# A change to a kernel

A Trainium2 kernel in Tile. Each change is traced through the code before it is run; then its result is given, and at the end why.

## The inputs

From the reference program:

~~~python
D_MODEL = 2048
BATCH = 1
SEQ = 256
DEPTH = 1
CHUNK = 64
Q_BLOCK = 128
EPS = 1e-6
ROPE_THETA = 10000.0
RET_HEADS = 8
RET_QK_DIM = 128
RET_V_DIM = 256
RET_QK_W = RET_HEADS * RET_QK_DIM
RET_V_W = RET_HEADS * RET_V_DIM
MLA_HEADS = 16
Q_LORA = 512
KV_LORA = 512
QK_NOPE = 128
QK_ROPE = 64
V_HEAD = 128
MLA_QK_DIM = QK_NOPE + QK_ROPE
MLA_V_W = MLA_HEADS * V_HEAD
D_FF = 4 * D_MODEL
IN_SPLITS = (RET_QK_W, RET_QK_W, RET_V_W, RET_V_W, Q_LORA, KV_LORA, QK_ROPE, D_MODEL, D_MODEL)
N_IN = sum(IN_SPLITS)
kernel_name = "hybrid_retention_mla_gated_encoder"
_drawn_inputs = setup_inputs
def setup_inputs(seed: int = 0) -> dict:
    key = jax.random.key(seed)
    ks = jax.random.split(key, 20)
    f32 = jnp.float32
    def nrm(k, shape, fan_in):
        return jax.random.normal(k, shape, f32) * (fan_in ** -0.5)
    def gain(k, shape):
        return 1.0 + 0.02 * jax.random.normal(k, shape, f32)
    x = jax.random.normal(ks[0], (BATCH, SEQ, D_MODEL), f32)
    start = jax.random.randint(ks[1], (BATCH, 1), 0, 4096, dtype=jnp.int32)
    positions = (start + jnp.arange(SEQ, dtype=jnp.int32)[None, :]).astype(jnp.int32)
    return {
        "x": x,
        "positions": positions,
        "norm_mix_g": gain(ks[2], (DEPTH, D_MODEL)),
        "w_in": nrm(ks[3], (DEPTH, D_MODEL, N_IN), D_MODEL),
        "ret_norm_g": gain(ks[4], (DEPTH, RET_V_W)),
        "w_ret_o": nrm(ks[5], (DEPTH, RET_V_W, D_MODEL), RET_V_W),
        "q_a_norm_g": gain(ks[6], (DEPTH, Q_LORA)),
        "w_q_b": nrm(ks[7], (DEPTH, Q_LORA, MLA_HEADS * MLA_QK_DIM), Q_LORA),
        "kv_a_norm_g": gain(ks[8], (DEPTH, KV_LORA)),
        "w_kv_b": nrm(ks[9], (DEPTH, KV_LORA, MLA_HEADS * (QK_NOPE + V_HEAD)), KV_LORA),
        "w_mla_o": nrm(ks[10], (DEPTH, MLA_V_W, D_MODEL), MLA_V_W),
        "w_out": nrm(ks[11], (DEPTH, D_MODEL, D_MODEL), D_MODEL),
        "norm_mlp_g": gain(ks[12], (DEPTH, D_MODEL)),
        "w_up": nrm(ks[13], (DEPTH, D_MODEL, D_FF), D_MODEL),
        "w_down": nrm(ks[14], (DEPTH, D_FF, D_MODEL), D_FF),
        "norm_f_g": gain(ks[15], (D_MODEL,)),
    }
def setup_inputs(seed=0):
    import zlib
    import numpy as np
    out = dict(_drawn_inputs(seed))
    spreads = {}
    factors = {'norm_mix_g': 3.887,
     'ret_norm_g': 22.912,
     'q_a_norm_g': 24.533,
     'kv_a_norm_g': 26.908,
     'norm_mlp_g': 12.366,
     'norm_f_g': 20.905}
    for name, (base, spread) in spreads.items():
        noise = np.random.default_rng([zlib.crc32(name.encode()), seed]).standard_normal(out[name].shape)
        drawn = base * np.exp(spread * noise) if base else spread * noise
        out[name] = __import__('jax').numpy.asarray(drawn.astype(out[name].dtype))
    for name, factor in factors.items():
        out[name] = (out[name] * factor).astype(out[name].dtype)
    return out
~~~

## The kernel

This version passes the check below. Parts that the changes do not touch are left out, as marked.

~~~python
import itertools
import math
from contextlib import ExitStack
import numpy as np
import concourse.bass as bass
import concourse.bacc as bacc
import concourse.tile as tile
from concourse import mybir
from concourse._compat import with_exitstack
from concourse.bass_utils import run_bass_kernel_spmd
F32 = mybir.dt.float32
F32R = mybir.dt.float32r
BF16 = mybir.dt.bfloat16
I32 = mybir.dt.int32
AF = mybir.ActivationFunctionType
ALU = mybir.AluOpType
P = 128
S = 256
D = 2048
KT = D // P
LORA = 512
LT = LORA // P
RH = 8
MH = 16
CHUNK = 64
DFF = 8192
FT = DFF // P
SU = 3
SJ = KT // 2
ST = SU * 1024 // P
EARLY, LATE = 6, 2
AHEAD = 4
PAIRED = 6
MAKE = 9, 2 * EARLY + 18
SUMS = (4, 7, 10), (0, 1, 2)
MANUAL = {getattr(mybir.EngineType, n) for n in ('Activation', 'DVE', 'PE', 'SP', 'Pool')}
SSF = 68
DP = FT // 2
KP = KT // 2
# ... lines 40 to 50 stand in the diff
EPS = 1e-6
QK_SCALE = float(192.0 ** -0.5)
LOWEST = -3.4e38
WARM = 8
MASKED = -3.0e38
MAGIC = 12582912.0
INV_2PI = float(np.float32(1.0 / (2.0 * math.pi)))
C1 = 6.25
C2 = 17.0 / 512.0
C3 = float(np.float32(2.0 * math.pi - C1 - C2))
PI_F = 3.1415925
V_MIX, V_RET, V_QA, V_KV, V_MLP, V_INV = 0, 16, 32, 36, 40, 56
N_VEC = 60
FIRSTS = 6
XN = (9, 13)
ANGLES = (0,) * 6 + (2,) * 8 + (0, 0)
FILL = 1, 1, 1, 1, 1, 1, 1, 1
LEAD = S + FIRSTS * P
C_ID, C_MASK = 0, 128
N_CONST = 512
def _consts():
    c = np.zeros((P, N_CONST), np.float32)
    c[:, C_ID : C_ID + P] = np.eye(P)
    p = np.arange(P)
    own = np.where(p[None, :] // CHUNK <= p[:, None] // CHUNK, 0.0, MASKED)
    c[:, C_MASK : C_MASK + 128] = own
    c[:, C_MASK + 256 : C_MASK + 384] = own
    return c
def _rope_cols():
    c = np.zeros((P, 4), np.float32)
    p = np.arange(P)
    inv64 = (10000.0 ** (-np.arange(64, dtype=np.float64) / 64)).astype(np.float32)
    inv32 = (10000.0 ** (-np.arange(32, dtype=np.float64) / 32)).astype(np.float32)
    c[:, 0] = np.tile(inv64, 2)
    c[:, 1] = np.tile(inv32, 4)
    c[:, 2] = np.where(p < 64, 1.0, -1.0)
    c[:, 3] = np.where(p % 64 < 32, 1.0, -1.0)
    return c
def _decay():
    lg = np.log(1.0 - 2.0 ** (-5.0 - np.arange(RH)))[None, :, None, None]
    m = np.arange(P)[:, None, None, None]
    n = np.arange(P)[None, None, None, :]
    diag = np.where(
        n // CHUNK < m // CHUNK, 0.0, np.exp(lg * np.abs(n - m))
    )
    diag = np.where(n // CHUNK > m // CHUNK, np.exp(lg * (n - m)), diag)
    off = np.exp(lg * (n + P - m))
    d = np.concatenate([diag, off], axis=2) * 128.0 ** -0.5
    return np.ascontiguousarray(d.reshape(P, RH, 256).astype(np.float32))
@with_exitstack
def block_kernel(ctx: ExitStack, tc: tile.TileContext, A):
    nc = tc.nc
    V, SC, G, PE = nc.vector, nc.scalar, nc.gpsimd, nc.tensor
    act = ctx.enter_context(tc.tile_pool(name="act", bufs=6))
    wp = ctx.enter_context(tc.tile_pool(name="wp", bufs=3))
    cp = ctx.enter_context(tc.tile_pool(name="cp", bufs=1))
    pmm = ctx.enter_context(tc.tile_pool(name="pmm", bufs=4, space=bass.MemoryType.PSUM))
    pat = ctx.enter_context(tc.tile_pool(name="pat", bufs=4, space=bass.MemoryType.PSUM))
    def big(name, dt=F32, shape=(P, KT, S)):
        return act.tile(list(shape), dt, tag="act16", name=name)
    class Pair:
        def __init__(self, name):
            self.t = [big(f"{name}{i}", F32R, (P, KT // 2, 2, S)) for i in range(2)]
        def both(self, k):
            return self.t[k // 8][:, k % 8].rearrange("p j n -> p (j n)")
        def hi(self, k, sl=slice(None)):
            return self.t[k // 8][:, k % 8, 0, sl]
        def lo(self, k, sl=slice(None)):
            return self.t[k // 8][:, k % 8, 1, sl]
        def span(self, k, n):
            b = self.t[k // 8][:, k % 8 : k % 8 + n]
            return b[:, :, 0], b[:, :, 1]
    class Lora:
        def __init__(self, t):
            self.t = t
        def both(self, k):
            return self.t[:, k].rearrange("p j n -> p (j n)")
        def hi(self, k, sl=slice(None)):
            return self.t[:, k, 0, sl]
        def lo(self, k, sl=slice(None)):
# ... lines 131 to 134 left out
        return pat.tile([P, 512], F32, tag="at", name=name)
# ... lines 136 to 138 left out
        dt, bufs = (F32, 5) if kind == "raw" else (F32R, 4)
        return wp.tile(shape, dt, tag=kind, bufs=bufs, name=f"{kind}{uid[0]}")
    def weights(src, shape, into=None):
        raw = wtile("raw", shape)
# ... lines 143 to 160 left out
    def t_unit(out, src, x):
        ws = [weights(src[:, half * HK : (half + 1) * HK], [P, HK, P]) for half in range(2)]
        for half, w in enumerate(ws):
            t_pass1(out, w, x, half * HK, HK, half == 0)
        for half, w in enumerate(ws):
# ... lines 166 to 175 left out
    def n_unit(outs, src, x, k0, nk, start, stop):
        for kh in range(0, nk, 2):
            w = weights(src[:, kh : kh + 2], [P, 2, 512])
            first, last = start and kh == 0, stop and kh == nk - 2
            for t, out in enumerate(outs):
                n_tile(out, w, x, t, k0 + kh, 2, first, last)
# ... lines 182 to 189 left out
    def combine(pair, j, o, pool=None):
        n = o.shape[1]
        if pool:
            x, q = (
                pool.tile([P, n, 2, 2, P], F32, tag=f"mix{i}", bufs=1, name=f"mix{i}{uid[0]}_{j}") for i in range(2)
# ... lines 195 to 197 left out
            x, q = wtile("raw", [P, n, 2, 2, P]), wtile("raw", [P, n, 4, P])
# ... lines 199 to 212 left out
    class Combos:
# ... lines 214 to 217 left out
        def make(self, c):
            if c % 2 == 0:
                self.t.append(big(f"{self.name}{c // 2}", F32R, (P, KT // 4, 2, 4, P)))
# ... lines 221 to 228 left out
    slot = [0]
    env = {}
    def rings(pool, more, sraw, forms, big=None):
        slot[0] = -1
# ... lines 233 to 246 left out
    class Step:
# ... lines 248 to 253 left out
            self.rb = wtile("raw", [P, 2, 512])
# ... lines 255 to 257 left out
                self.ra = wtile("raw", [P, 2, 512])
# ... lines 259 to 262 left out
        def prep(self, part):
            if part == 0:
                V.tensor_tensor(
                    out=self.fa, in0=self.rb[:, 1:].to_broadcast([P, 2, 512]), in1=self.ra, op=ALU.add
                )
                self.middle()
            r = (self.ra, self.fa, self.fb, self.rb[:, :1])[part]
            hi, lo = pair([P, r.shape[1], 512])
            split(hi, lo, r)
            self.ws[part] = hi, lo
            if part == 0:
                V.tensor_tensor(out=self.fb[:, 0], in0=self.fa[:, 0], in1=self.ra[:, 1], op=ALU.add)
                V.tensor_tensor(out=self.fb[:, 1], in0=self.fb[:, 0], in1=self.rb[:, 0], op=ALU.add)
        def middle(self):
            pass
        def mm(self, part):
# ... lines 279 to 283 left out
            first, last = self.j == 0, self.j == SJ - 1
            for f, i, o in PRODUCTS:
                if i == part:
                    ah, al = self.x.get(f, self.j)
                    q = self.qs[f]
                    PE.matmul(q, ah, hi[:, o], start=first, stop=False)
# ... lines 290 to 294 left out
    class Banks:
# ... lines 296 to 312 left out
    class Tokens:
        def __init__(self, pair, j, sets):
            self.pair, self.j, self.sets = pair, j, sets
# ... lines 316 to 318 left out
        mix = prep = cut = load
# ... lines 320 to 322 left out
        def get(self, f):
            if f in Combos.RAW:
                return self.block(*Combos.RAW[f])
            c = self.sets[self.j]
            return c[:, 0, Combos.FORM[f]], c[:, 1, Combos.FORM[f]]
    class Eight:
        def __init__(self, banks, src, h, into=None):
            self.banks, self.src, self.h, self.into, self.raw, self.ws = banks, src, h, into, {}, {}
        def load(self, part):
            if part == self.h.direct:
                self.h.load()
            self.raw[part] = wtile("raw", [P, 2, 512])
            nc.sync.dma_start(self.raw[part], self.src[:, 1:3] if part else self.src[:, 0::3])
        def prep(self, part):
            if part == 0:
                self.h.prep()
            if self.into:
                if part == 0:
                    self.over = big(f"over{uid[0]}", F32R, (P, 2, 2, 2, 512))
                hi, lo = self.over[:, part, 0], self.over[:, part, 1]
            else:
                hi, lo = pair([P, 2, 512])
            split(hi, lo, self.raw.pop(part))
            self.ws[part] = hi, lo
        def add(self, part, t, c):
            hi, lo = self.ws[part]
            i = c if part else 1 - c
            self.banks.add(ROLE[t, c], self.h.block(part, t), (hi[:, i], lo[:, i]))
        def mm(self, part):
            for t in range(2):
                for c in range(2):
                    self.add(part, t, c)
            self.ws.pop(part)
            self.after(part)
        def after(self, part):
            pass
    class Seven(Step):
        def __init__(self, banks, src, h, n, end=None):
            super().__init__(None, src, None, n, None, end)
            self.banks, self.h = banks, h
        def load(self, part):
            if part == 0:
                self.h.load()
            super().load(part)
        def prep(self, part):
            if part == 0:
                self.h.mix()
                self.h.prep()
            super().prep(part)
        def middle(self):
            self.h.cut()
# ... lines 374 to 385 left out
        banks.rest = {(0, 0): q5, (0, 1): e, (1, 0): f, (1, 1): t3}
# ... lines 387 to 394 left out
    later = []
    def soon(n):
        for entry in list(later):
            entry[0] -= 1
            if entry[0] < 0:
                later.remove(entry)
                entry[1]()
    def stream(parts, after):
        loaded = prepped = 0
        for n, (it, h) in enumerate(parts):
# ... lines 405 to 408 left out
            while prepped < min(len(parts), n + ahead + 1):
                parts[prepped][0].prep(parts[prepped][1])
# ... lines 411 to 414 left out
    def product(parts, name, src, x, sets, tmp, at, done, order):
        count = sum(isinstance(p, Seven) for p, h in parts if h == 0)
        for half in range(len(at)):
            banks = Banks(name, half, KP, len(at[half]))
            def end(banks=banks, half=half):
                sums = partial(banks, tmp)
                late = max(at[half]) > KP - 3
                later.extend([d if late else 2 * d + 1, lambda: next(sums)] for d in range(2))
            def last(part, banks=banks, half=half):
                if part:
                    for t in range(2):
                        for c in range(2):
                            later.append([2 * t + c, lambda t=t, c=c: done(banks, t, c, 2 * half + c)])
            s = list(range(len(sets)))[: len(at[half])]
            n = [j for j in order if j not in s]
            for m in range(KP):
                if m in at[half]:
                    j = s.pop(0)
                    st = Seven(banks, src[half, j], Tokens(x, j, sets), count, end if m == max(at[half]) else None)
                    parts += [(st, h) for h in range(4)]
                    count += 1
                else:
                    j = n.pop(0)
                    st = Eight(banks, src[half, j], Tokens(x, j, sets))
# ... lines 439 to 508 left out
    firsts = [(mmps if j < 4 else atps)(f"first{j}") for j in range(FIRSTS)]
# ... lines 510 to 512 left out
    def angles():
        V.tensor_copy(posf, posi)
        yield
        for j, (ang, kk) in enumerate(turned):
# ... lines 517 to 530 left out
    with tc.manual_schedule(engines=MANUAL):
        rows, turning = [], angles()
        def fetch(k):
            t = lead0[:, N_VEC:] if k == 0 else wtile("raw", [P, LEAD])
            d = N_VEC + k * LEAD
            cuts = {0: (-N_VEC, S, S + 3 * P, LEAD), 1: (0, S + 3 * P, LEAD)}.get(k, (0, LEAD))
            for c0, c1 in zip(cuts, cuts[1:]):
                o = N_VEC if k == 0 else 0
                nc.sync.dma_start((lead0 if k == 0 else t)[:, o + c0 : o + c1], A["lead"][:, d + c0 : d + c1])
            rows.append(t)
# ... lines 541 to 546 left out
        for k in range(KT):
            if k > 1:
                fetch(k)
            if k == 4:
                nc.sync.dma_start(posi, A["positions"].partition_broadcast(P))
            elif k == 10:
                nc.sync.dma_start(con, A["con"])
            if k in XN:
                r = XN.index(k)
                nc.sync.dma_start(xn[:, r], A["x"][r * P : (r + 1) * P])
# ... lines 557 to 572 left out
            for _ in range(ANGLES[k]):
                next(turning, None)
# ... lines 575 to 593 left out
    def table(j):
# ... lines 595 to 605 left out
        tabs.append((cos, sin))
# ... lines 607 to 623 left out
    class Turned:
        def __init__(self, u):
            self.u, self.raw, self.ws = u, {}, {}
        def load(self, part):
            self.raw[part] = wtile("raw", [P, HK, P])
            nc.sync.dma_start(self.raw[part], A["w_rqk"][self.u][:, part * HK : (part + 1) * HK])
        def prep(self, part):
            hi, lo = pair([P, HK, P])
            split(hi, lo, self.raw.pop(part))
            self.ws[part] = hi, lo
        def mm(self, part):
# ... lines 635 to 639 left out
            if part:
# ... lines 641 to 644 left out
                if i:
                    later.append([1, lambda: rope(qk[:, :, h], vals.pop(h), *tabs[0], 64)])
    vals = {}
    rv = big("rv", shape=(P, 2, D))
    def tokens(out, act):
        def done(banks, t, c, col):
            o = out[:, t, col * 512 : (col + 1) * 512]
            V.tensor_tensor(out=o, in0=banks.q[ROLE[t, c]], in1=banks.rest[t, c], op=ALU.add)
            later.append([1, lambda: SC.activation(o, o, act, scale=rx[:, t : t + 1])])
        return done
    def run(parts, after=lambda n: None):
        with tc.manual_schedule(engines=MANUAL):
            stream(parts, after)
            while later:
                soon(0)
    def room(name, more, sraw, big=None):
        ctx = ExitStack()
        pool = ctx.enter_context(tc.tile_pool(name=name, bufs=1))
        tmp = pool.tile([P, 4, 512], F32, name=f"{name}sums")
# ... lines 664 to 666 left out
    sums = big("sumsa", shape=(P, 8, 512))
    tmp = sums[:, :4]
    rings(None, 2, False, sums[:, 4:].rearrange("p (a b) n -> p a b n", a=2), spare)
    xs = [xc[:, i] for i in range(3)]
    parts = [(t, h) for t in map(Turned, range(FIRSTS, 2 * RH)) for h in range(2)]
    product(parts, "rv", A["w_rv"], x, xs, tmp, SEVEN["rv"], tokens(rv, AF.Copy), range(KP))
# ... lines 673 to 675 left out
    def gates(banks, t, c, col):
# ... lines 677 to 680 left out
        later.append([1, lambda: SC.activation(o, o, AF.Silu, scale=rx[:, t : t + 1])])
    product(parts, "rg", A["w_rg_s"], x, xs, tmp, SEVEN["rg"], gates, range(KP))
    making = iter([])
    def after(n):
# ... lines 685 to 692 left out
        next(making, None)
# ... lines 694 to 698 left out
    def n_cols(name, src, x, c, between=()):
        pss = [mmps(f"{name}{c}{t}") for t in range(2)]
        todo = iter(between)
        for kq in range(4):
            n_unit(pss, src[4 * c + kq], x, 4 * kq, 4, kq == 0, kq == 3)
            fn = next(todo, None)
# ... lines 705 to 708 left out
    def lora_norm(s, parts):
# ... lines 710 to 715 left out
        for i, (t, c0, ps) in enumerate(parts):
# ... lines 717 to 745 left out
    def compress():
        for t in range(2):
            pkv.append([mmps(f"kv{t}"), mmps(f"kw{t}")])
        for k in range(0, KT, 2):
            for half in range(2):
                w = weights(A["w_ckv"][k // 2, half], [P, 2, 288])
# ... lines 752 to 761 left out
    def queries():
        pcq.extend(atps(f"cq{t}") for t in range(2))
        for k in range(0, KT, 2):
            w = weights(A["w_cq"][k // 2], [P, 2, 512])
# ... lines 766 to 770 left out
            else:
                next(making, None)
# ... lines 773 to 782 left out
    if True:
        preps, sds, ons = {}, {}, {}
        def ret_gates():
            for g in range(2, RH // 2):
                pss = [mmps(f"rg{g}{t}") for t in range(2)]
                for kq in range(4):
                    for kh in range(2):
                        src = A["w_rg"][4 * g - 8 + kq][:, 2 * kh : 2 * kh + 2]
# ... lines 791 to 797 left out
        def ret_prep(h):
# ... lines 799 to 806 left out
            nc.sync.dma_start(dec, A["dec"][:, h])
# ... lines 808 to 829 left out
            on = rp.tile([P, 2, S], F32, tag="on", bufs=3, name=f"on{h}")
# ... lines 831 to 860 left out
        for h in range(RH):
            next(gates, None)
# ... lines 863 to 867 left out
            for _ in range(FILL[h]):
                next(gates, None)
            ret_values(h)
        next(kvs)
        next(kvs)
        ret_out(RH - 2)
        next(kvs)
        next(kvs)
# ... lines 876 to 878 left out
    for _ in range(4):
        next(kvs)
# ... lines 881 to 894 left out
    xs.append(xd[:, 0])
    parts = product([], "gr", A["w_gret"], x, xs, tmp, SEVEN["gr"], tokens(m1, AF.Sigmoid), range(KP))
    def after(n):
# ... lines 898 to 904 left out
        if n >= gm_at + 1:
            next(turning, None)
    product(parts, "yr", A["w_ret_o"], ry, [yc[:, i] for i in range(yc.shape[1])], tmp, SEVEN["yr"], gated, range(KP))
    gm_at = len(parts)
    gm = cc = None
    product(
        parts, "gm", A["w_gmla"], x, xs, tmp, SEVEN["gm"], lambda *a: tokens(gm, AF.Sigmoid)(*a), range(KP)
# ... lines 912 to 917 left out
    with ExitStack() as mctx:
# ... lines 919 to 927 left out
        for j, b in enumerate(sides):
# ... lines 929 to 931 left out
        for j, b in enumerate(sides):
# ... lines 933 to 936 left out
        def mla_scores(h):
# ... lines 938 to 949 left out
            for j, sl in enumerate(parts):
# ... lines 951 to 954 left out
            for j, sl in enumerate(parts):
# ... lines 956 to 960 left out
            for j, sl in enumerate(parts):
# ... lines 962 to 987 left out
        def mla_projections(g):
            j0 = 2 * (g % 2)
            raw = rope_pool.tile([P, 2, S], F32, tag="val", bufs=2, name=f"raw{g}")
            for i, ps in lora_pair(A["w_qpe"][g // 2, :, j0 : j0 + 2], cq, g == 0):
                join(raw[:, i], ps)
                if i:
# ... lines 994 to 996 left out
                    for j, b in enumerate(sides):
# ... lines 998 to 1007 left out
            for jj in range(2):
                js = slice(2 * jj, 2 * jj + 2)
                qh = []
                for i, ps in lora_pair(A["w_qn"][g, :, js], cq, g == jj == 0):
# ... lines 1012 to 1016 left out
                    qh.append((q0[:, :P], qs))
                    yield
                for i, ps in lora_pair(A["w_kn"][g, :, js], ckv, g == jj == 0):
# ... lines 1020 to 1027 left out
            for kh in range(2):
                n_unit(pss, A["w_v"][g, :, 2 * kh : 2 * kh + 2], ckv, 2 * kh, 2, kh == 0, kh == 1)
# ... lines 1030 to 1036 left out
        mob = [Banks("mo", half, KP, n) for half, n in enumerate((0, 4))]
        def mla_out_begin():
            rings(None, 0, False, None)
            todo = itertools.chain(*(combine(my, 2 * i, msets[:, 2 * i : 2 * i + 2]) for i in range(2)))
            for j in range(6):
                d = Eight(mob[0], A["w_mla_o"][0, j], Tokens(my, j, None))
                for part in range(2):
                    d.load(part)
                    d.prep(part)
                    d.mm(part)
                    if 2 * j + part >= MADE:
                        next(todo, None)
# ... lines 1049 to 1055 left out
        def mla_attention(g):
            plan = {}
            slots = SLOTS[g == 3]
            for fn, when in zip((mla_scores, mla_turn, mla_values), slots):
                for i in range(4):
                    plan.setdefault(when[i], []).append((fn, 4 * g + i))
# ... lines 1062 to 1065 left out
        def interleave(a, b):
            for _ in a:
                next(b, None)
# ... lines 1069 to 1084 left out
    def mlp_turn(c, jj, d, ps=atps):
        kt = 4 * c + 2 * jj
        pT = transposed(f"ht{c}{jj}", hn, kt, ps)
        def cut():
            for j in range(2):
                g = vec[:, V_MLP + kt + j : V_MLP + kt + j + 1]
                split(hT.hi(kt + j), hT.lo(kt + j), pT[:, j * S : (j + 1) * S], scale=g)
        later.append([d, cut])
    def merge_turn(c, jj, ps):
        kt = 4 * c + 2 * jj
        pT = transposed(f"mt{c}{jj}", gm, kt, ps)
        later.append([1, lambda: split(*mg.span(kt, 2), pT.rearrange("p (j n) -> p j n", j=2))])
# ... lines 1097 to 1107 left out
    def at(n, fn):
        plan.setdefault(n, []).append(fn)
# ... lines 1110 to 1121 left out
    def summed(c, t, ps):
        h = entry(c, t)
        V.tensor_tensor(out=h, in0=ps, in1=h, op=ALU.add)
        later.append([0, lambda: SC.activation(ps, h, AF.Square, accum_out=ssh[:, t, c : c + 1])])
    class Chunk:
        def __init__(self, c, m, outs):
            self.c, self.m, self.outs = c, m, outs
        def load(self, part):
            self.raw = wtile("raw", [P, 2, 512])
            k = self.m % 2 * 2
            nc.sync.dma_start(self.raw, A["w_out"][4 * self.c + self.m // 2][:, k : k + 2])
        def prep(self, part):
            self.w = pair([P, 2, 512])
            split(*self.w, self.raw)
        def mm(self, part):
            c, m, outs = self.c, self.m, self.outs
            if m == 0:
                outs.extend(atps(f"wo{c}{t}") for t in range(2))
            for t in range(2):
                n_tile(outs[t], self.w, mg, t, 2 * m, 2, m == 0, m == 7)
            if m == 7:
                later.extend([t * (c == 0), lambda t=t: summed(c, t, outs[t])] for t in range(2))
    def over(banks):
        def fn(part):
            if part:
                for i, (t, c) in enumerate(((0, 0), (1, 0), (0, 1), (1, 1))):
                    later.append([i, lambda t=t, c=c: merged(banks, t, c)])
        return fn
    def in_pairs(banks, src, x, seq, used, then, over):
        count, steps = sum(k == 7 for k, _ in seq), 0
        for k, j in seq:
            h = Tokens(x, j, used)
            if k == 7:
                steps += 1
                def end():
                    sums = partial(banks, wsums)
                    later.extend([d, lambda: next(sums)] for d in range(2))
                    then()
                it = Seven(banks, src[j], h, steps - 1, end if steps == count else None)
                parts.extend((it, part) for part in range(4))
            else:
                it = Eight(banks, src[j], h)
                parts.extend((it, part) for part in range(2))
        if over:
            it.after = over
    def mo_half(half, seq):
        used = [msets[:, i] for i in range(4)]
        in_pairs(mob[half], A["w_mla_o"][half], my, seq, used, lambda: None, over(mob[half]))
# ... lines 1170 to 1175 left out
    def chunks(c):
        outs = []
        parts.extend((Chunk(c, m, outs), 0) for m in range(8))
# ... lines 1179 to 1182 left out
    def raised():
# ... lines 1184 to 1187 left out
        later.extend([2 + t, lambda t=t: fn(t)] for t in range(2))
    def ended(part):
        if part:
            for i, (c, t) in enumerate(((0, 0), (0, 1), (1, 0), (1, 1))):
                later.append([i, lambda t=t, c=c: summed(2 + c, t, wob.q[ROLE[t, c]])])
    seq = [(7 if j in FINAL else 8, j) for j in FORDER]
    used = {j: wsets[:, i] for i, j in enumerate(FINAL)}
    def final(seq, then):
        return in_pairs(wob, A["w_out_s"], mg, seq, used, raised, then)
# ... lines 1197 to 1200 left out
    at(base + 1, lambda: nc.sync.dma_start(hn, A["x"].rearrange("(t p) d -> p t d", p=P)))
    for i in range(4):
        at(base + 3 + i, lambda i=i: merge_turn(2 + i // 2, i % 2, atps))
    at(base + FSETS, lambda: makings.append(combine(mg, FINAL[0], wsets[:, :2])))
    for jj in range(2):
        at(mid + 9, lambda jj=jj: mlp_turn(0, jj, jj + 1))
    at(base + MAKE0, lambda: makings.append(hc.make(0)))
# ... lines 1208 to 1213 left out
    at(off + 2, lambda: makings.append(hc.make(1)))
# ... lines 1215 to 1220 left out
    hid = [
        hidd.tile([P, 2, S], F32, name=f"hid{i}") if i in WHOLE else hidd.tile([P, 2, 2, S], F32, name=f"hid{i}")
# ... lines 1223 to 1225 left out
    def store(pair, t):
        if pair in WHOLE:
# ... lines 1228 to 1234 left out
        later.append([1, rest])
# ... lines 1236 to 1243 left out
    class Unit:
        def __init__(self, i, order, between=None):
            self.i, self.order, self.between, self.raw, self.ws = i, order, between, {}, {}
        def load(self, part):
            self.raw[part] = wtile("raw", [P, HK, P])
            k = (part ^ self.order) * HK
            nc.sync.dma_start(self.raw[part], A["w_up"][self.i][:, k : k + HK])
        def prep(self, part):
            hi, lo = pair([P, HK, P])
            split(hi, lo, self.raw.pop(part))
            self.ws[part] = hi, lo
# ... lines 1255 to 1265 left out
        def evict(self):
# ... lines 1267 to 1272 left out
            V.tensor_tensor(out=u[:, n], in0=t[:, 0], in1=t[:, 1], op=ALU.add)
            def rest():
                for f in (AF.Relu, AF.Square):
                    SC.activation(u[:, n : n + 1], u[:, n : n + 1], f)
                if n:
                    store(pair, open_pairs.pop(pair))
            later.append([2, rest])
    turns = []
    def turn(u, jj):
        pT = atps(f"zt{u}{jj}")
        for j in range(2):
            kt = 2 * jj + j
            for t in range(2):
                o = j * S + t * P
                src = zo[:, 0, 2 * t + kt // 4, kt % 4 * P : kt % 4 * P + P]
                PE.transpose(pT[:, o : o + P], src, ident)
        square(4 * u + jj, pT)
    def step(u, j, qs):
        def end():
            sums = s_end(qs, zo[:, 0].rearrange("p (t c) n -> p t c n", t=2), zo[:, 1])
            next(sums)
            later.extend([d, lambda: next(sums)] for d in SUMS[u == SU - 1])
            turns.extend(lambda jj=jj: turn(u, jj) for jj in range(4))
        def between():
            if turns and j:
                turns.pop(0)()
        return Step(qs, A["w_up_s"][u, j], hc, j, between, end)
    def drain(n):
        def fn(part):
            for _ in range(n[part]):
                turns.pop(0)()
        return fn
    early = [Unit(i, 1) for i in range(EARLY)]
    parts += [(e, h) for h in range(2) for e in early]
    units = list(range(EARLY, FT - ST - LATE))
    slots = [(u, j, h) for u in range(SU) for j in range(SJ) for h in (1, 3)][:-1]
    whole = [t for t in slots if t[2] == 3]
    room = len(units) - len(whole)
    halves = [t for t in slots if t[2] == 1]
    if room >= 0:
        use = set(whole) | {halves[i * len(halves) // room] for i in range(room)}
    else:
        use = {t for t in whole if t[1] != PAIRED or t[0] >= -room}
    for u in range(SU):
        qs = {}
        for j in range(SJ):
            st = step(u, j, qs)
            for h in range(4):
                parts.append((st, h))
                if (u, j, h) in use:
                    un = Unit(units.pop(0), 0)
                    parts += [(un, 0), (un, 1)]
    assert not units
    for n, i in enumerate(range(FT - ST - LATE, FT - ST)):
        un = Unit(i, 0, drain(((0, 1), (1, 2))[n]))
        parts += [(un, 0), (un, 1)]
    down = len(parts)
    combs, sets = {}, {}
    ssf = cp.tile([P, 2, SSF], F32, name="ssf")
    rf = cp.tile([P, 2], F32, name="rf")
    class Hidden:
        def __init__(self, j):
            self.j = j
            self.direct = j not in WHOLE
        def load(self):
            if self.direct:
                self.t = hp.tile([P, 2, 2, S], F32R, tag="dd", bufs=5, name=f"dd{uid[0]}")
                nc.sync.dma_start(self.t.bitcast(F32), hid[self.j])
            else:
                self.raw = held(f"hl{uid[0]}")
                nc.sync.dma_start(self.raw, hid[self.j])
        def prep(self):
            if not self.direct:
                self.t = hp.tile([P, 2, 2, S], F32R, tag="ds", bufs=2, name=f"ds{uid[0]}")
                split(self.t[:, 0], self.t[:, 1], self.raw)
        def mix(self):
            self.q = None
            if self.j not in sets:
                if self.direct:
                    self.raw = held(f"hl{uid[0]}")
# ... lines 1353 to 1360 stand in the diff
                r = self.raw.rearrange("p k (t n) -> p (k t) n", t=2)
                V.tensor_tensor(
                    out=q[:, :2], in0=r[:, :1].to_broadcast([P, 2, P]), in1=r[:, 1:3], op=ALU.subtract
                )
                V.tensor_tensor(out=q[:, 2], in0=q[:, 1], in1=r[:, 1], op=ALU.subtract)
                V.tensor_tensor(out=q[:, 3], in0=q[:, 2], in1=r[:, 3], op=ALU.add)
        def cut(self):
            if self.q is not None:
                split(sets[self.j][:, 0], sets[self.j][:, 1], self.q)
        def block(self, k, t):
            ts = slice(t * P, (t + 1) * P)
            return self.t[:, 0, k, ts], self.t[:, 1, k, ts]
        def get(self, f):
            if f in Combos.RAW:
                return self.block(*Combos.RAW[f])
# ... lines 1376 to 1381 stand in the diff
        def narrow(self, t, c):
            last = mmps("dnlast")
            for q, cs in ((self.banks.q[ROLE[t, c]], slice(0, 256)), (last, slice(256, 512))):
                own = q is last
                for part, (hi, lo) in self.ws.items():
                    i = c if part else 1 - c
                    ah, al = self.h.block(part, t)
                    q = q[:, :256]
                    PE.matmul(q, ah, hi[:, i, cs], start=own and part == 0, stop=False)
                    PE.matmul(q, ah, lo[:, i, cs], start=False, stop=False)
                    PE.matmul(q, al, hi[:, i, cs], start=False, stop=part == 1)
            return last
    def residual(half, t, c):
        o = (2 * half + c) * 512
        return hn2[:, t, o : o + 512]
    def fold(half, t, c, p):
        h = residual(half, t, c)
        V.scalar_tensor_tensor(h, in0=p, scalar=rh2[:, t : t + 1], in1=h, op0=ALU.mult, op1=ALU.add)
    def finish(half, t, c, n, lo=0, hi=512):
        h = residual(half, t, c)[:, lo:hi]
        ps = both[half].q[ROLE[t, c]][:, lo:hi]
        V.scalar_tensor_tensor(h, in0=ps, scalar=rh2[:, t : t + 1], in1=h, op0=ALU.mult, op1=ALU.add)
        def square():
            o = gt[:, 1, c * 512 + lo : c * 512 + hi] if half else ps
            SC.activation(o, h, AF.Square, accum_out=ssf[:, t, n : n + 1])
        return square
    def scale(t, c):
        h = residual(0, t, c)
        V.tensor_tensor(out=h, in0=h, in1=gt[:, 0, c * 512 : (c + 1) * 512], op=ALU.mult)
    def placed(seven, at):
        s, n = list(seven), [j for j in (*range(ST // 2, DP), *range(ST // 2)) if j not in seven]
        return [(s if m in at else n).pop(0) for m in range(DP)]
    def sums(t, n):
        r = rf[:, t : t + 1]
        if n == 2:
            V.reduce_sum(r, ssf[:, t, :3], axis=mybir.AxisListType.X)
            V.tensor_scalar(r, r, 1.0 / D, EPS, op0=ALU.mult, op1=ALU.add)
            return
        V.scalar_tensor_tensor(r, in0=ssf[:, t, n : n + 1], scalar=1.0 / D, in1=r, op0=ALU.mult, op1=ALU.add)
        if n == 4:
            G.tensor_tensor(out=r, in0=r, in1=negh[:, :1], op=ALU.pow)
    def normalize(t, lo, hi, eng=nc.sync):
        r = rf[:, t : t + 1]
        o = hn2[:, t, lo:hi]
        if lo < 1024:
            SC.activation(o, o, AF.Copy, scale=r)
        else:
# ... lines 1429 to 1439 stand in the diff
        def end(banks=banks):
            sums = partial(banks, gt[:, 1].rearrange("p (i n) -> p i n", i=4))
# ... lines 1442 to 1449 stand in the diff
            elif half and m == 1:
                hooks[len(parts)] = len(FETCH)
            if m in at:
                st = Seven(banks, A["w_down"][half, j], Hidden(j), count, end if m == max(at) else None)
                parts += [(st, h) for h in range(4)]
                count += 1
            elif half and m >= DP - KEPT:
# ... lines 1457 to 1463 stand in the diff
        for fn in plan.pop(n, ()):
            fn()
        if makings and (n < off + 2 * EARLY or n % 2 == 0):
            if next(makings[0], makings) is makings:
                makings.pop(0)
        if n == off - 1:
            wctx.close()
            zd = zctx.enter_context(tc.tile_pool(name="zd", bufs=1))
            env["forms"] = big("forms", shape=(P, 4, 2, 512))
        if n == down - 8:
            zctx.close()
            hp = ctx.enter_context(tc.tile_pool(name="hp", bufs=1))
        if n == off + 3:
            keep = hidd.tile([P, 2, D], F32, name="hnkeep")
            SC.dma_start(keep, hn)
            zo = big("zo", shape=(P, 2, 4, 512))
        elif n - off in MAKE:
            makings.append(hc.make(2 + MAKE.index(n - off)))
        at = hooks.get(n, -1)
        if at == 0:
            hn2 = big("hn2", shape=(P, 2, D))
            gt = big("gt", shape=(P, 2, D))
        if 0 <= at < 4:
            t, part = at % 2, slice(at // 2 * 1024, at // 2 * 1024 + 1024)
            nc.sync.dma_start(hn2[:, t, part], keep[:, t, part])
        elif at == 4:
            nc.sync.dma_start(gt[:, 0], A["norm_f_g"].partition_broadcast(P))
        elif at == len(FETCH):
            for t in range(2):
                for c in range(2):
                    def one(t=t, c=c):
                        later.append([1, finish(0, t, c, c)])
                    later.append([2 * t + c, one])
                    later.append([6 + 2 * t + c, lambda t=t, c=c: scale(t, c)])
    zo = keep = hn2 = gt = hp = zd = None
    rings(zp, MORE, True, wforms)
    with tc.manual_schedule(engines=MANUAL):
        stream(parts, after)
        assert not later
        for t in range(2):
            for c in range(2):
                for d in kept:
                    if (t, c) == (1, 1) and d is kept[-1]:
                        tail = d.narrow(t, c)
                        continue
                    for part in range(2):
                        d.add(part, t, c)
                if c == 0:
                    finish(1, t, 0, 2)()
                    if t:
                        for i in range(2):
                            normalize(0, 512 * i + 1024, 512 * i + 1536)
                            normalize(0, 512 * i, 512 * i + 512)
                    sums(t, 2)
                else:
                    square = finish(1, t, 1, 3, 0, 256)
                    square()
                    square = finish(1, t, 1, 4, 256, 512)
                    if t:
                        h = residual(1, 1, 1)[:, 256:]
                        V.scalar_tensor_tensor(
                            h, in0=tail[:, :256], scalar=rh2[:, 1:], in1=h, op0=ALU.mult, op1=ALU.add
                        )
                    square()
                    sums(t, 3)
                    sums(t, 4)
        for lo, hi in ((1024, 1280), (0, 256), (1280, 2048), (256, 1024)):
            normalize(1, lo, hi, SC if lo < 1024 else nc.sync)
def _t_units(w):
    k, n = w.shape
    return np.ascontiguousarray(w.reshape(k // P, P, n // P, P).transpose(2, 1, 0, 3))
def _n_units(w):
    k, n = w.shape
    u = w.reshape(k // 512, 4, P, n // 512, 512).transpose(3, 0, 2, 1, 4)
    return np.ascontiguousarray(u.reshape(-1, P, 4, 512))
def _s_steps(w):
    k, n = w.shape
    b = w.reshape(k // 256, 2, P, n // 1024, 2, 512)
    q = np.stack([b[:, 0, :, :, 1], b[:, 1, :, :, 0], b[:, 1, :, :, 1], b[:, 0, :, :, 0]], axis=3)
    return np.ascontiguousarray(q.transpose(2, 0, 1, 3, 4))
def _cols(v):
    return np.asarray(v).reshape(-1, P).T
def kernel(x, positions, norm_mix_g, w_in, ret_norm_g, w_ret_o, q_a_norm_g, w_q_b,
           kv_a_norm_g, w_kv_b, w_mla_o, w_out, norm_mlp_g, w_up, w_down, norm_f_g):
# ... lines 1548 to 1560 left out
    ins = {
# ... lines 1562 to 1586 left out
        "w_down": _s_steps(np.asarray(w_down)[0]),
# ... lines 1588 to 1590 left out
    A = {
        n: nc.dram_tensor(n, a.shape, mybir.dt.from_np(a.dtype), kind="ExternalInput").ap()
        for n, a in ins.items()
    }
    A["out"] = nc.dram_tensor("out", (S, D), F32, kind="ExternalOutput").ap()
    with tile.TileContext(nc, schedule_with_timeline_sim=True) as tc:
        block_kernel(tc, A)
    res = run_bass_kernel_spmd(nc, [ins], core_ids=[0])
    return np.asarray(res.results[0]["out"]).reshape(1, S, D)
~~~

## The check

Each version is built for the chip and then run in the instruction-level simulator with its race detector on. The run must end, and the outputs must be finite and agree with the reference within bounds. A version can fail by a data race, a semaphore race, a deadlock, NaN or inf, wrong values, a read of memory that it has not written, or a refusal by the build. The simulator fills memory that was never written with NaN and refuses most reads of bytes that still belong to an earlier tile. Tile gives a tile its slot at its first write; tiles of one tag take their slots in the order in which the code first writes them, while other ready work may be reordered; a deadlock over slots is found when the kernel is built.

## Change 1, to the kernel above

~~~diff
--- before.py
+++ after.py
@@ -40,11 +40,12 @@
 XC = 2, 10
 EARLIES = 7, 15, 60
 SEVEN = {"rg": ((2, 4, 5),), "rv": ((2, 4, 5), (2, 4, 5)), "gr": ((1, 3, 5, 6), (2, 4, 5)), "yr": ((2, 4, 5), (2, 4, 5)), "gm": ((3, 5, 6), (2, 4, 5))}
-DS = (3, 6, 8, 11, 13, 16, 18, 20, 22, 24, 26), (3, 5, 7, 9, 11, 13, 15, 17, 19, 21, 23, 25, 27)
+DS = (3, 6, 8, 11, 13, 16, 18, 20, 22, 24, 26), (3, 5, 7, 9, 11, 13, 15, 17, 19, 21, 23, 25, 27, 28)
 MADE, MERGE, MORDER = 5, 1, ((8, 4), (8, 5), (7, 0), (8, 6), (7, 1), (7, 2), (7, 3), (8, 7))
 FINAL, FORDER, FSETS, HEAD, MAKE0 = (4, 5), (0, 1, 2, 3, 6, 4, 5, 7), 8, 3, 35
 WHOLE = (14, 17, 20, 23, 26, 30, 31, 8, 9, 10, 11)
-EVERY = 3
+BORDER = (29,)
+ENDS = ((1, 5), (3, 7)), ((0, 2), (1, 3))
 FETCH = 3, 6, 10, 13, 16
 KEPT = 3
 MORE = 3
@@ -1353,8 +1354,8 @@
                     V.tensor_tensor(
                         out=self.raw, in0=self.t[:, 0].bitcast(F32), in1=self.t[:, 1].bitcast(F32), op=ALU.add
                     )
-                n = len(sets) % len(WHOLE)
-                if len(sets) < len(WHOLE) and n % 4 == 0:
+                n = len(sets) % 12
+                if len(sets) < 12 and n % 4 == 0:
                     combs[n // 4] = big(f"comb{n // 4}", F32R, (P, 4, 2, 4, P))
                 sets[self.j] = combs[n // 4][:, n % 4]
                 self.q = q = held(f"dq{uid[0]}").rearrange("p k (t n) -> p (k t) n", t=2)
@@ -1376,6 +1377,13 @@
             i = {5: 0, 2: 1, 6: 2, 4: 3}[f]
             c = sets[self.j]
             return c[:, 0, i], c[:, 1, i]
+    class Sets(Eight):
+        def prep(self, part):
+            super().prep(part)
+            if part == 0:
+                self.h.mix()
+            else:
+                self.h.cut()
     class Kept(Eight):
         def mm(self, part):
             pass
@@ -1429,11 +1437,12 @@
             V.scalar_tensor_tensor(o, in0=o, scalar=r, in1=gt[:, 0, lo:hi], op0=ALU.mult, op1=ALU.mult)
         eng.dma_start(A["out"][t * P : (t + 1) * P, lo:hi], o)
     both = [Banks("dn", half, DP, len(at)) for half, at in enumerate(DS)]
-    extra = [j for j in range(DP) if j not in WHOLE][: len(DS[1]) - len(WHOLE)]
-    again = list(WHOLE)
-    for i, j in enumerate(extra):
-        again.insert(EVERY * (i + 1) - 1, j)
-    orders = placed(WHOLE, DS[0]), placed(again, DS[1])
+    first = placed(WHOLE, DS[0])
+    extra = [first[m] for m in BORDER]
+    again = [*WHOLE, *extra]
+    for i, j in enumerate([j for j in first if j not in again][: len(DS[1]) - len(again)]):
+        again.insert(3 * i + 2, j)
+    orders = first, placed(again, DS[1])
     hooks, kept, count = {}, [], 0
     for half, banks in enumerate(both):
         at = DS[half]
@@ -1442,8 +1451,9 @@
             def spread(t):
                 for c in range(2):
                     fold(banks.half, t, c, banks.rest[t, c])
-            later.extend([2 * d + 1, lambda: next(sums)] for d in range(2))
-            later.extend([2 * d + 5, lambda d=d: spread(d)] for d in range(2))
+            for (n, m), d in zip(ENDS[banks.half], range(2)):
+                later.append([n, lambda: next(sums)])
+                later.append([m, lambda d=d: spread(d)])
         for m, j in enumerate(orders[half]):
             if half == 0 and m in FETCH:
                 hooks[len(parts)] = FETCH.index(m)
@@ -1457,7 +1467,7 @@
                 kept.append(Kept(banks, A["w_down"][half, j], Hidden(j), m != DP - 2))
                 parts += [(kept[-1], h) for h in range(2)]
             else:
-                d = Eight(banks, A["w_down"][half, j], Hidden(j))
+                d = (Eight if half or m not in BORDER else Sets)(banks, A["w_down"][half, j], Hidden(j))
                 parts += [(d, h) for h in range(2)]
     def after(n):
         nonlocal zo, keep, hn2, gt, hp, zd
~~~

### Trace

1. The diff, in order.
   - `DS[1]` gains 28 (13 to 14 entries). `EVERY` goes; `BORDER = (29,)` and `ENDS` arrive.
   - `mix` counts sets modulo 12 instead of `len(WHOLE)` = 11. This touches `combs` (tag act16) and `sets`.
   - New class `Sets(Eight)`: `mix` after prep 0, `cut` after prep 1. This touches the `held` tiles, one `comb` quarter and tag dd.
   - `extra`, `again` and `orders` are rebuilt.
   - The delays of `next(sums)` and `spread` come from `ENDS`. They touch PSUM `rest`, `gt[:, 1]` and `hn2`.
   - The `else` branch builds `Sets` in half 0 at m = 29.

2. Orders. DP = 32 and ST // 2 = 12. The non-WHOLE list of `first` is 12, 13, 15, 16, 18, 19, 21, 22, 24, 25, 27, 28, 29, 0..7, which is 21 entries; with 11 Sevens that makes 32. All 11 entries of `DS[0]` lie below 29, so `first[29]` is entry 18, j = 5, and `extra = [5]`. `again` starts as 12 items. The comprehension gives the first two others of `first`, 12 and 13, inserted at positions 2 and 5. The result is 14, 17, 12, 20, 23, 13, 26, 30, 31, 8, 9, 10, 11, 5. That is 14 entries for 14 places, and 18 others fill the rest, so no `pop(0)` meets an empty list and every j appears once. The kept places 29..31 receive 4, 6, 7.

3. Sets in half 0. The eleven Sevens fill n = 0..10; tiles are made at n = 0, 4, 8. At m = 29, `len(sets)` is 11, so n = 11, and `combs[2][:, 3]` is inside shape `(P, 4, 2, 4, P)`. No fourth tile is created.

4. Sets in half 1. j = 12 at m = 7 finds `len(sets)` = 12 and n = 0, and `len(sets) < 12` stops a new tile. It overwrites the forms of WHOLE[0] = 14. Is 14 still needed? Its Seven stands at m = 3, followed by parts of m = 4, 5, 6. Its `mm` calls come before the overwriting `cut` provided the prep lead is under the 12 or so parts between; that lead is in the omitted lines, though `AHEAD` is 4. j = 13 at m = 13 takes n = 1, which belonged to 17, used at m = 5. j = 5 keeps quarter 11, untouched until m = 28. The write-after-read is ordered by Tile's tracking of the comb tile.

5. `Sets.prep`. Does `mix` have its operand? j = 5 is not in `WHOLE`, so `direct` is True. `if part == self.h.direct` then loads the hidden pair at part 1, since True equals 1. `super().prep(0)` calls `h.prep`, which does nothing for direct, and then `mix` reads `self.t[:, 0]`. So load(1) must be called before prep(0): the load cursor must lead the prep cursor by at least one part. The deciding lines of `stream` are left out. The printed loop issues loads before `while prepped < ...`, and loads are plainly meant to run ahead of preps, but the amount cannot be seen. This remains open and is the change's main risk; a failure would be a missing attribute at build.

6. Rest of `mix`. `self.raw = held(...)` is written by the V add, then `q` reads `self.raw`: four blocks, with the same operations as the direct Sevens 12 and 13. `cut` at prep 1 tests `self.q is not None` and splits into `sets[5]`. The writer of `sets[5]` thus precedes the reader at half 1, m = 28. There `mix` sets `self.q = None` and finds j present, so `cut` skips. `get` reads `block` from a freshly loaded dd tile and the forms from the set.

7. act16 slots, six of 16 KiB. `hn2`, `gt`, `forms` and three combs can be live. The kept steps with `m != DP - 2` (29 and 31) each need an `over` tile. Does the longer life of `combs[2]` starve them? `combs[0]` holds 14, 17, 20, 23, then 12 and 13: last use m = 13. `combs[1]` holds 26, 30, 31, 8: last use m = 21. `combs[2]` holds 9, 10, 11, 5: now last used at m = 28. The two earlier ones free exactly the two slots needed, before the preps of m = 29 and 31.

8. Tag dd, five slots. In half 1 the users near the end are m = 18, 20, 22, 24, 26 (Eights), 28 (Seven 5), then 29, 30, 31. The tile of m = 31 waits for m = 24, whose matmuls stand long before the kept adds. The held three plus 26 and 28 make five, so no cycle forms. Tag ds is used by m = 25 and 27 only, two slots.

9. Adjacent Sevens at 27 and 28. `fa` and `fb` are written at prep 0 and read through prep 2, while the next prep 0 comes after this step's prep 3 in program order. So even one buffer would give waits on earlier instructions only. `FORDER` with `FINAL` = (4, 5) places two adjacent Sevens in the same stream too. The raw ring is likewise released by earlier preps.

10. Delays. `soon` fires an entry of delay d on its (d+1)-th call. Half 0 gets `next` at 1 and 3, `spread` at 5 and 7, the same as `2 * d + 1` and `2 * d + 5`. Half 1 gets `next` at 0 and 1, `spread` at 2 and 3, so both generator steps precede any read of `banks.rest`. After the last Seven part only three kept steps of two parts remain: with the call of `soon` in that Seven part itself, seven calls for the four needed. The old delays of 7 would have needed eight, so shortening them is what satisfies `assert not later`. The lambdas capture `sums` once per `end`, and `d=d` is bound.

11. PSUM. `partial` runs as soon as the Seven at m = 28 ends. The kept `mm` is `pass`, so only the tail adds to the ROLE banks afterwards. The PSUM page of the Trainium skill warns that two engines on one bank and quadrant collide; here Tile's dependencies put the vector reads after the matmuls. `fold` adds to `hn2` before `finish` reads the same view, and `gt[:, 1]` is next written as scratch by the tail's squares, after those folds in code. The `Banks` constructor receives `len(at)` = 14, consistent with the 14 Sevens built.

12. Accuracy: one more step of 32 uses the seven-product form, with the same hi/lo split, which is a small change in rounding.

13. Weighing. Orders and slots close on printed lines; sets and delays also rest on the omitted lines of `stream`. The riskiest new access is `mix` reading the dd tile of j = 5 at prep 0; it rests on loads leading preps in `stream`, partly unseen. The other new access, `sets[5]` at m = 28, is closed by `n = len(sets) % 12`, which leaves quarter 11 alone. The forecast is a pass.

Verdict before the run: it passes the check (chance of passing: 79 in 100).

### Result

The version passed the check. It also gave the right result on a Trainium2 chip.

## Why change 1 passed

A near version deadlocked:

~~~text
DeadlockException: Deadlock detected!
Tile comb3_12909 (needed by I-12938, InstTensorCopy from kernel.py::473) is waiting for a slot of tag 'act16' of pool 'act' (bufs=6); all of that tag's slots are held by comb0_11704, comb1_12177, comb2_12590, forms_8267, gt_11801, hn2_11800.
Tile raw1340_13022 (needed by I-13023, InstDMACopy from kernel.py::336) is waiting for a slot of tag 'raw' of pool 'wp' (bufs=5); all of that tag's slots are held by raw1329_12901, raw1330_12932, raw1331_12952, raw1334_12980, raw1337_13000.
If the tiles on a line above must be live at the same time, raise bufs= for their tag or give some of them another tag.
[cut]
~~~

From that version to this one:

~~~diff
--- before.py
+++ after.py
@@ -45,5 +45,5 @@
 FINAL, FORDER, FSETS, HEAD, MAKE0 = (4, 5), (0, 1, 2, 3, 6, 4, 5, 7), 8, 3, 35
 WHOLE = (14, 17, 20, 23, 26, 30, 31, 8, 9, 10, 11)
-BORDER = (28, 29, 30)
+BORDER = (29,)
 ENDS = ((1, 5), (3, 7)), ((0, 2), (1, 3))
 FETCH = 3, 6, 10, 13, 16
@@ -1355,6 +1355,6 @@
                         out=self.raw, in0=self.t[:, 0].bitcast(F32), in1=self.t[:, 1].bitcast(F32), op=ALU.add
                     )
-                n = len(sets)
-                if n % 4 == 0:
+                n = len(sets) % 12
+                if len(sets) < 12 and n % 4 == 0:
                     combs[n // 4] = big(f"comb{n // 4}", F32R, (P, 4, 2, 4, P))
                 sets[self.j] = combs[n // 4][:, n % 4]
@@ -1440,5 +1440,8 @@
     first = placed(WHOLE, DS[0])
     extra = [first[m] for m in BORDER]
-    orders = first, placed([*WHOLE, *extra], DS[1])
+    again = [*WHOLE, *extra]
+    for i, j in enumerate([j for j in first if j not in again][: len(DS[1]) - len(again)]):
+        again.insert(3 * i + 2, j)
+    orders = first, placed(again, DS[1])
     hooks, kept, count = {}, [], 0
     for half, banks in enumerate(both):
~~~

The place most easily broken is the tag `act16` of pool `act`, with `bufs=6`. The down projection keeps `forms`, `hn2`, `gt` and three combs there, which is all six slots. The change adds one set during half 0, while every comb is still wanted by half 1.

In the near version `BORDER = (28, 29, 30)` makes 11 + 3 = 14 sets in half 0. The test `n % 4 == 0` on an unwrapped `len(sets)` asks for a fourth comb at n = 12. The message names exactly that: `comb3_12909` waits, and the slots are held by `comb0_11704`, `comb1_12177`, `comb2_12590`, `forms_8267`, `gt_11801`, `hn2_11800`. The combs' readers come later, so none is released. The second line, `raw1340_13022`, is likely a follow-on.

Here `BORDER = (29,)` stops at 12 sets, and `len(sets) < 12` allows only three combs. j = 12 and j = 13 reuse quarters 0 and 1 in half 1, at m = 7 and 13, after 14 and 17 were used at m = 3 and 5. The rewritten `again` supplies those two and fills 14 places. The rule, six slots per tag, comes from the code and the message.

The trace in hindsight. Steps 3 and 7 decided it: no fourth comb, and the six live tiles match the message.

Step 4 is false in "the 12 or so parts between": between the Seven at m = 3 and that at m = 7 stand m = 4, 5, 6, with 2 + 4 + 2 = 8 parts.

Step 8 is false in "Tag ds is used by m = 25 and 27 only": in the range it lists, from m = 18, the WHOLE indices 31, 8 and 9 also use it, at m = 19, 21 and 23.

Step 1 is false in "PSUM `rest`": `tokens` passes `banks.rest[t, c]` as `in1` beside the PSUM bank `banks.q[ROLE[t, c]]`, and the Trainium skill's PSUM page lets a VectorE instruction take only one tensor input from PSUM, so `rest` lies in SBUF.

Step 5 and the prep lead in step 4 rested on left-out lines of `stream`. The build and the right values settle that `load(1)` precedes `prep(0)` and that the overwritten quarters were no longer needed.

To carry over. When a change caches more sets in a pool whose tag is already full, count the tiles created before the first old one has its last reader, and check that reused quarters are rewritten only after their last use.
